# Re-laying the late part of the SBUF arena and prefetching pair 0's expert weights earlier

A Trainium2 kernel in raw Bass, reviewed for correctness before it was run.

## The reference

~~~python
import jax, jax.numpy as jnp
from jax import lax
import numpy as np
D_MODEL = 2048
BATCH = 1
SEQ = 256
DEPTH = 1
DEC_BATCH = 8
DEC_SEQ = 4
PAST_LEN = 1024
PAGE_SIZE = 128
HEAD_DIM = 128
N_MIX_HEADS = D_MODEL // HEAD_DIM
MEM_HEADS = 4
FOX_HEADS = (N_MIX_HEADS - MEM_HEADS) // 2
HGRN_HEADS = N_MIX_HEADS - MEM_HEADS - FOX_HEADS
FOX_W = FOX_HEADS * HEAD_DIM
HGRN_W = HGRN_HEADS * HEAD_DIM
MEM_W = MEM_HEADS * HEAD_DIM
MIX_W = FOX_W + HGRN_W + MEM_W
IN_W = 3 * FOX_W + FOX_HEADS + 4 * HGRN_W + MEM_W
MEM_TOKENS = 256
Q_BLOCK = 128
HGRN_CHUNK = 64
N_GROUPS = 4
EXPERTS_PER_GROUP = 8
N_EXPERTS = N_GROUPS * EXPERTS_PER_GROUP
EXPERT_FF = D_MODEL // 4
TOP_K = 2
MOE_BLOCK = 128
EPS = 1e-6
FOX_FORGET_BIAS = 2.0
kernel_name = 'hymba_fox_hgrn2_hier_moe_step'
def rms_norm(x, g):
    xf = x.astype(jnp.float32)
    y = xf * lax.rsqrt(jnp.mean(xf * xf, axis=-1, keepdims=True) + EPS)
    return (y * g.astype(jnp.float32)).astype(x.dtype)
def project(xn, w_in, b_f, g_fq, g_fk, lb, g_mq):
    B, L, _ = xn.shape
    sizes = (FOX_W, FOX_W, FOX_W, FOX_HEADS, HGRN_W, HGRN_W, HGRN_W, HGRN_W)
    cuts, acc = [], 0
    for s in sizes:
        acc += s
        cuts.append(acc)
    fq, fk, fv, ff, hq, hf, hi, hg, mq = jnp.split(xn @ w_in, cuts, axis=-1)
    heads = lambda t, n: t.reshape(B, L, n, HEAD_DIM)
    fox_q = rms_norm(heads(fq, FOX_HEADS), g_fq)
    fox_k = rms_norm(heads(fk, FOX_HEADS), g_fk)
    fox_v = heads(fv, FOX_HEADS)
    fox_logf = jax.nn.log_sigmoid((ff + b_f).astype(jnp.float32))
    z = heads(hf, HGRN_HEADS).astype(jnp.float32)
    hgrn_logf = jnp.logaddexp(jnp.log(lb), jnp.log1p(-lb) + jax.nn.log_sigmoid(z))
    hgrn_k = -jnp.expm1(hgrn_logf)
    hgrn_q = jax.nn.silu(heads(hq, HGRN_HEADS)) * HEAD_DIM ** -0.5
    hgrn_v = heads(hi, HGRN_HEADS)
    mem_q = rms_norm(heads(mq, MEM_HEADS), g_mq)
    return fox_q, fox_k, fox_v, fox_logf, hgrn_q, hgrn_k, hgrn_v, hgrn_logf, hg, mem_q
def fox_attend(q, k, v, c_q, c_k, q_pos, k_pos):
    s = jnp.einsum('bqhd,bkhd->bhqk', q, k).astype(jnp.float32) * HEAD_DIM ** -0.5
    s = s + (jnp.swapaxes(c_q, 1, 2)[..., :, None] - jnp.swapaxes(c_k, 1, 2)[..., None, :])
    s = jnp.where(k_pos[None, :] <= q_pos[:, None], s, -jnp.inf)
    p = jax.nn.softmax(s, axis=-1).astype(v.dtype)
    return jnp.einsum('bhqk,bkhd->bqhd', p, v)
def fox_prompt(q, k, v, logf):
    B, S, H, Dh = q.shape
    nb = S // Q_BLOCK
    c = jnp.cumsum(logf, axis=1)
    k_pos = jnp.arange(S)
    qb = jnp.moveaxis(q.reshape(B, nb, Q_BLOCK, H, Dh), 1, 0)
    cb = jnp.moveaxis(c.reshape(B, nb, Q_BLOCK, H), 1, 0)
    def block(args):
        i, q_i, c_i = args
        q_pos = i * Q_BLOCK + jnp.arange(Q_BLOCK)
        return fox_attend(q_i, k, v, c_i, c, q_pos, k_pos)
    o = lax.map(block, (jnp.arange(nb), qb, cb))
    return jnp.moveaxis(o, 0, 1).reshape(B, S, H, Dh)
def hgrn2_chunked(q, k, v, logf, S0):
    B, L, H, Dk = q.shape
    out_dtype, st_dtype = v.dtype, S0.dtype
    q, k, v, logf = (a.astype(jnp.float32) for a in (q, k, v, logf))
    C = HGRN_CHUNK if L % HGRN_CHUNK == 0 else L
    n = L // C
    to_chunks = lambda a: jnp.moveaxis(a.reshape(B, n, C, *a.shape[2:]), 1, 0)
    tri = jnp.tril(jnp.ones((C, C), bool))[None, :, :, None, None]
    def step(S, inp):
        qc, kc, vc, gc = inp
        b = jnp.cumsum(gc, axis=1)
        o_inter = jnp.einsum('bthk,bhkv->bthv', qc * jnp.exp(b), S)
        diff = b[:, :, None] - b[:, None, :]
        decay = jnp.exp(jnp.where(tri, diff, -jnp.inf))
        A = jnp.einsum('bthk,btshk,bshk->bhts', qc, decay, kc)
        o_intra = jnp.einsum('bhts,bshv->bthv', A, vc)
        b_last = b[:, -1]
        S_new = S * jnp.exp(b_last)[..., None] + jnp.einsum(
            'bshk,bshv->bhkv', kc * jnp.exp(b_last[:, None] - b), vc)
        return S_new, o_inter + o_intra
    S_fin, o = lax.scan(step, S0.astype(jnp.float32),
                        (to_chunks(q), to_chunks(k), to_chunks(v), to_chunks(logf)))
    o = jnp.moveaxis(o, 0, 1).reshape(B, L, H, -1)
    return o.astype(out_dtype), S_fin.astype(st_dtype)
def memory_kv(mem, g_mem, w_mkv, g_mk):
    B, M, _ = mem.shape
    mk, mv = jnp.split(rms_norm(mem, g_mem) @ w_mkv, 2, axis=-1)
    mk = rms_norm(mk.reshape(B, M, MEM_HEADS, HEAD_DIM), g_mk)
    return mk, mv.reshape(B, M, MEM_HEADS, HEAD_DIM)
def memory_attend(q, mk, mv):
    s = jnp.einsum('bqhd,bmhd->bhqm', q, mk).astype(jnp.float32) * HEAD_DIM ** -0.5
    p = jax.nn.softmax(s, axis=-1).astype(mv.dtype)
    return jnp.einsum('bhqm,bmhd->bqhd', p, mv)
def merge_heads(fox_o, hgrn_o, hg, mem_o, g_hn, w_out):
    B, L = fox_o.shape[:2]
    hgrn_o = rms_norm(hgrn_o, g_hn).reshape(B, L, HGRN_W) * jax.nn.silu(hg)
    cat = jnp.concatenate([fox_o.reshape(B, L, FOX_W), hgrn_o, mem_o.reshape(B, L, MEM_W)], axis=-1)
    return cat @ w_out
def expert_dispatch(x, expert, gate, w_gate, w_up, w_down):
    T, D = x.shape
    A = T * TOP_K
    n_blocks = -(-(A + N_EXPERTS * (MOE_BLOCK - 1)) // MOE_BLOCK)
    cap = n_blocks * MOE_BLOCK
    flat_e = expert.reshape(A)
    flat_t = jnp.repeat(jnp.arange(T, dtype=jnp.int32), TOP_K)
    flat_g = gate.reshape(A)
    order = jnp.argsort(flat_e)
    e_sorted = flat_e[order]
    counts = jnp.zeros((N_EXPERTS,), jnp.int32).at[flat_e].add(1)
    padded = (counts + MOE_BLOCK - 1) // MOE_BLOCK * MOE_BLOCK
    pad_start = jnp.cumsum(padded) - padded
    start = jnp.cumsum(counts) - counts
    dest = pad_start[e_sorted] + jnp.arange(A, dtype=jnp.int32) - start[e_sorted]
    slot_tok = jnp.full((cap,), T, jnp.int32).at[dest].set(flat_t[order])
    slot_gate = jnp.zeros((cap,), jnp.float32).at[dest].set(flat_g[order])
    block_first = jnp.arange(n_blocks, dtype=jnp.int32) * MOE_BLOCK
    block_e = jnp.minimum(jnp.searchsorted(jnp.cumsum(padded), block_first, side='right'), N_EXPERTS - 1)
    x_pad = jnp.concatenate([x, jnp.zeros((1, D), x.dtype)], axis=0)
    def run(args):
        e, tok = args
        xb = x_pad[tok]
        return (jax.nn.silu(xb @ w_gate[e]) * (xb @ w_up[e])) @ w_down[e]
    y = lax.map(run, (block_e, slot_tok.reshape(n_blocks, MOE_BLOCK))).reshape(cap, D)
    y = y * slot_gate[:, None].astype(y.dtype)
    return jnp.zeros((T + 1, D), y.dtype).at[slot_tok].add(y)[:T]
def hier_moe(xn, w_rg, b_rg, w_re, b_re, w_gate, w_up, w_down):
    B, L, D = xn.shape
    T = B * L
    x = xn.reshape(T, D)
    g_logits = (x @ w_rg + b_rg).astype(jnp.float32)
    g_sel = jnp.argmax(g_logits, axis=-1)
    g_prob = jnp.take_along_axis(jax.nn.softmax(g_logits, axis=-1), g_sel[:, None], axis=1)
    e_logits = (x @ w_re + b_re).astype(jnp.float32).reshape(T, N_GROUPS, EXPERTS_PER_GROUP)
    e_in = jnp.take_along_axis(e_logits, g_sel[:, None, None], axis=1)[:, 0]
    top_v, top_i = lax.top_k(e_in, TOP_K)
    gate = g_prob * jax.nn.softmax(top_v, axis=-1)
    expert = (g_sel[:, None] * EXPERTS_PER_GROUP + top_i).astype(jnp.int32)
    return expert_dispatch(x, expert, gate, w_gate, w_up, w_down).reshape(B, L, D)
def setup_inputs(seed: int = 0) -> dict:
    key = jax.random.key(seed)
    ks = iter(jax.random.split(key, 40))
    nrm = lambda shape, scale=1.0: jax.random.normal(next(ks), shape, jnp.float32) * scale
    gain = lambda shape: 1.0 + 0.02 * nrm(shape)
    n_pages = PAST_LEN // PAGE_SIZE
    n_used = DEC_BATCH * n_pages
    n_pool = n_used + max(1, n_used // 4)
    page_table = jax.random.permutation(next(ks), n_pool)[:n_used].reshape(DEC_BATCH, n_pages).astype(jnp.int32)
    return {
        'x_prompt': nrm((BATCH, SEQ, D_MODEL)),
        'x_sample': nrm((DEC_BATCH, DEC_SEQ, D_MODEL)),
        'cache_fox_k': nrm((DEPTH, n_pool, PAGE_SIZE, FOX_HEADS, HEAD_DIM)),
        'cache_fox_v': nrm((DEPTH, n_pool, PAGE_SIZE, FOX_HEADS, HEAD_DIM)),
        'cache_fox_logf': jax.nn.log_sigmoid(FOX_FORGET_BIAS + nrm((DEPTH, n_pool, PAGE_SIZE, FOX_HEADS))),
        'cache_mem_k': nrm((DEPTH, DEC_BATCH, MEM_TOKENS, MEM_HEADS, HEAD_DIM)),
        'cache_mem_v': nrm((DEPTH, DEC_BATCH, MEM_TOKENS, MEM_HEADS, HEAD_DIM)),
        'state_hgrn': nrm((DEPTH, DEC_BATCH, HGRN_HEADS, HEAD_DIM, HEAD_DIM), 0.5),
        'page_table': page_table,
        'mem_prompt': nrm((BATCH, MEM_TOKENS, D_MODEL)),
        'g_attn_norm': gain((DEPTH, D_MODEL)),
        'w_in': nrm((DEPTH, D_MODEL, IN_W), D_MODEL ** -0.5),
        'b_fox_f': FOX_FORGET_BIAS + 0.1 * nrm((DEPTH, FOX_HEADS)),
        'g_fox_q': gain((DEPTH, HEAD_DIM)),
        'g_fox_k': gain((DEPTH, HEAD_DIM)),
        'lb_logits': nrm((DEPTH + 1, HGRN_W), 0.1),
        'g_hgrn_out': gain((DEPTH, HEAD_DIM)),
        'g_mem_norm': gain((DEPTH, D_MODEL)),
        'w_mem_kv': nrm((DEPTH, D_MODEL, 2 * MEM_W), D_MODEL ** -0.5),
        'g_mem_q': gain((DEPTH, HEAD_DIM)),
        'g_mem_k': gain((DEPTH, HEAD_DIM)),
        'w_out': nrm((DEPTH, MIX_W, D_MODEL), MIX_W ** -0.5),
        'g_ffn_norm': gain((DEPTH, D_MODEL)),
        'w_router_group': nrm((DEPTH, D_MODEL, N_GROUPS), D_MODEL ** -0.5),
        'b_router_group': nrm((DEPTH, N_GROUPS), 0.01),
        'w_router_expert': nrm((DEPTH, D_MODEL, N_EXPERTS), D_MODEL ** -0.5),
        'b_router_expert': nrm((DEPTH, N_EXPERTS), 0.01),
        'w_gate_e': nrm((DEPTH, N_EXPERTS, D_MODEL, EXPERT_FF), D_MODEL ** -0.5),
        'w_up_e': nrm((DEPTH, N_EXPERTS, D_MODEL, EXPERT_FF), D_MODEL ** -0.5),
        'w_down_e': nrm((DEPTH, N_EXPERTS, EXPERT_FF, D_MODEL), EXPERT_FF ** -0.5),
    }
def reference(x_prompt, x_sample, cache_fox_k, cache_fox_v, cache_fox_logf, cache_mem_k, cache_mem_v,
              state_hgrn, page_table, mem_prompt, g_attn_norm, w_in, b_fox_f, g_fox_q, g_fox_k,
              lb_logits, g_hgrn_out, g_mem_norm, w_mem_kv, g_mem_q, g_mem_k, w_out, g_ffn_norm,
              w_router_group, b_router_group, w_router_expert, b_router_expert,
              w_gate_e, w_up_e, w_down_e):
    Bp = x_prompt.shape[0]
    Bd, L = x_sample.shape[:2]
    P = page_table.shape[1] * cache_fox_k.shape[2]
    lbs = jnp.cumsum(jax.nn.softmax(lb_logits.astype(jnp.float32), axis=0), axis=0)
    hp, hs = x_prompt, x_sample
    fkp, fvp, flp, hsp, mkp, mvp, fks, fvs, fls, hss = ([] for _ in range(10))
    for l in range(DEPTH):
        lb = lbs[l].reshape(HGRN_HEADS, HEAD_DIM)
        fq, fk, fv, flf, hq, hk, hv, hlf, hg, mq = project(
            rms_norm(hp, g_attn_norm[l]), w_in[l], b_fox_f[l], g_fox_q[l], g_fox_k[l], lb, g_mem_q[l])
        fox_o = fox_prompt(fq, fk, fv, flf)
        S0 = jnp.zeros((Bp, HGRN_HEADS, HEAD_DIM, HEAD_DIM), jnp.float32)
        hgrn_o, S_p = hgrn2_chunked(hq, hk, hv, hlf, S0)
        mk, mv = memory_kv(mem_prompt, g_mem_norm[l], w_mem_kv[l], g_mem_k[l])
        mem_o = memory_attend(mq, mk, mv)
        hp = hp + merge_heads(fox_o, hgrn_o, hg, mem_o, g_hgrn_out[l], w_out[l])
        hp = hp + hier_moe(rms_norm(hp, g_ffn_norm[l]), w_router_group[l], b_router_group[l],
                           w_router_expert[l], b_router_expert[l], w_gate_e[l], w_up_e[l], w_down_e[l])
        fkp.append(fk); fvp.append(fv); flp.append(flf); hsp.append(S_p); mkp.append(mk); mvp.append(mv)
        fq, fk, fv, flf, hq, hk, hv, hlf, hg, mq = project(
            rms_norm(hs, g_attn_norm[l]), w_in[l], b_fox_f[l], g_fox_q[l], g_fox_k[l], lb, g_mem_q[l])
        k_all = jnp.concatenate([cache_fox_k[l][page_table].reshape(Bd, P, FOX_HEADS, HEAD_DIM), fk], axis=1)
        v_all = jnp.concatenate([cache_fox_v[l][page_table].reshape(Bd, P, FOX_HEADS, HEAD_DIM), fv], axis=1)
        lf_past = cache_fox_logf[l][page_table].reshape(Bd, P, FOX_HEADS).astype(jnp.float32)
        c_all = jnp.cumsum(jnp.concatenate([lf_past, flf], axis=1), axis=1)
        c_all = c_all - c_all[:, -1:]
        fox_o = fox_attend(fq, k_all, v_all, c_all[:, P:], c_all, P + jnp.arange(L), jnp.arange(P + L))
        hgrn_o, S_s = hgrn2_chunked(hq, hk, hv, hlf, state_hgrn[l])
        mem_o = memory_attend(mq, cache_mem_k[l], cache_mem_v[l])
        hs = hs + merge_heads(fox_o, hgrn_o, hg, mem_o, g_hgrn_out[l], w_out[l])
        hs = hs + hier_moe(rms_norm(hs, g_ffn_norm[l]), w_router_group[l], b_router_group[l],
                           w_router_expert[l], b_router_expert[l], w_gate_e[l], w_up_e[l], w_down_e[l])
        fks.append(fk); fvs.append(fv); fls.append(flf); hss.append(S_s)
    return (hp, hs,
            jnp.stack(fkp), jnp.stack(fvp), jnp.stack(flp), jnp.stack(hsp), jnp.stack(mkp), jnp.stack(mvp),
            jnp.stack(fks), jnp.stack(fvs), jnp.stack(fls), jnp.stack(hss))
_drawn_inputs = setup_inputs
def setup_inputs(seed=0):
    import zlib
    import numpy as np
    out = dict(_drawn_inputs(seed))
    spreads = {}
    factors = {'g_fox_q': 14.61,
     'g_fox_k': 8.123,
     'g_hgrn_out': 11.51,
     'g_mem_norm': 2.795,
     'g_mem_q': 8.0,
     'g_mem_k': 2.946,
     'b_router_group': 28.227,
     'b_router_expert': 18.03,
     'g_ffn_norm': 3.879,
     'cache_fox_logf': 2.779}
    for name, (base, spread) in spreads.items():
        noise = np.random.default_rng([zlib.crc32(name.encode()), seed]).standard_normal(out[name].shape)
        drawn = base * np.exp(spread * noise) if base else spread * noise
        out[name] = __import__('jax').numpy.asarray(drawn.astype(out[name].dtype))
    for name, factor in factors.items():
        out[name] = (out[name] * factor).astype(out[name].dtype)
    return out
~~~

## The kernel before

This version passed the check below.

Parts that the change does not touch are left out, as marked.

~~~python
from contextlib import ExitStack
import concourse.bass as bass
from concourse import mybir
D = 2048
P = 128
KC = D // P
SEQ = 256
NB, NL = 8, 4
NS = NB * NL
T = SEQ + NS
TILES = [(0, P), (P, P), (SEQ, NS)]
MEM = 256
HF, HG, HM = 6, 6, 4
FW, MW = HF * P, HM * P
IN_W = 7 * FW + HF + MW
FF_COL = 3 * FW
NPG, PG = 8, 128
POOL = 80
PAST = NPG * PG
KEYS = PAST + NS
CH = 16
NCH = SEQ // CH
NE, NG, EPG = 32, 4, 8
FFW = 512
FB = FFW // P
EPS = 1e-6
SCALE = float(P) ** -0.5
NEG = -1.0e30
HQ, HFG, HI, HGT, FQ, FK, FV, MQ = 0, 6, 12, 18, 24, 30, 36, 42
NBLK = 46
NN = HF + HF + HM + HM + HG
SLOTS = 32
XQ = P // SLOTS
QUADS = NE // XQ
GROUPS = 6
FRONT = 4480
GPQ = GROUPS - 1
RING = 7
RING_DONE = [128 * QUADS] * 3 + [0] * 3
def build(nc, x_prompt, x_sample, cache_fox_k, cache_fox_v, cache_fox_logf, cache_mem_k, cache_mem_v,
# ... lines 41 to 46 left out
    ALU, ACT, AX = mybir.AluOpType, mybir.ActivationFunctionType, mybir.AxisListType
# ... lines 48 to 52 left out
    w_out_d = w_out[0].rearrange("(k p) n -> p k n", p=P)
    w_gate_r = w_gate_e[0].rearrange("e (q p k) n -> e q p k n", q=2, p=P)
    w_up_r = w_up_e[0].rearrange("e (q p k) n -> e q p k n", q=2, p=P)
    w_down_r = w_down_e[0].rearrange("e (q p k) n -> e q p k n", q=2, p=P)
# ... lines 57 to 65 left out
    with ctx:
        ctx.enter_context(nc.allow_non_contiguous_dma(reason="small vectors and column blocks"))
        def sb(name, shape, dt=f32):
            return ctx.enter_context(nc.sbuf_tensor(name, shape, dt))
        def sem(name):
            return ctx.enter_context(nc.semaphore(name))
# ... lines 72 to 91 left out
        G_ATT, G_MEM, G_FFN = cols[:, 0:KC], cols[:, KC:2 * KC], cols[:, 2 * KC:3 * KC]
# ... lines 93 to 106 left out
        RAW = 0
        CAT = RAW + NBLK * T
        MRAW = CAT + KC * T
        MTOK = MRAW + 8 * MEM
        TOK = MTOK + 2 * 1024
        WORK = TOK + 9 * FW
# ... lines 113 to 121 left out
        ktok, vtok = (view(TOK + n * 3 * FW, 3, FW) for n in range(2))
        xT = view(WORK, KC, T)
        wslot = [view(WORK + KC * T + n * KC * 384, KC, 384) for n in range(2)]
        w_ff = view(WORK + KC * T + 2 * KC * 384, KC, HF)
        WEND = WORK + KC * T + 2 * KC * 384 + KC * HF
        w_ff_strip = view(WEND - KC * HF, KC * HF + 32)
# ... lines 128 to 137 left out
        def in_front(rows, *dims):
            n = 1
            for d in dims:
                n *= d
            a = front[0:rows, front_at[0]:front_at[0] + n]
            front_at[0] += n
            assert front_at[0] <= FRONT
            if len(dims) == 2:
                return a.rearrange("p (a b) -> p a b", b=dims[1])
            if len(dims) == 3:
                return a.rearrange("p (a b c) -> p a b c", b=dims[1], c=dims[2])
            return a
        vpar = view(TOK, 2, 2, FW)
        vsam = view(TOK + 4 * FW, FW)[0:NS]
        states = view(TOK + 5 * FW, NCH, P)
        vmask = [view(TOK + 5 * FW + NCH * P + n * 4 * P, 4, P) for n in range(2)]
        ff_strips = view(TOK + 5 * FW + NCH * P, T)
        s_in = [view(MTOK + n * NB * P, NB, P) for n in range(2)]
        ktil = in_front(P, 3, P)
        parity = sb("parity", [P, 2])
        strip_sum = sb("strip_sum", [P, 32])
        probs = view(RAW, 2, SEQ)
        probsT = view(RAW + 2 * SEQ, 2, 2, P)
        kpage = [view(TOK + (6 + g) * FW, FW) for g in range(3)] + [view(RAW + 1024 + g * FW, FW) for g in range(5)]
        vpage = [[view(WORK + (4 + g) * FW, FW) for g in range(NPG)],
                 [view(MTOK + 5 * MEM + g * FW, FW) for g in range(6)] + [view(RAW + FV * T + g * FW, FW) for g in range(2)]]
        keysT = view(WORK + 12 * FW, HF, PAST)
        dprob = view(WORK + 12 * FW + HF * PAST, 256 + NS)
        same_row = view(WORK + 12 * FW + HF * PAST + 256 + NS, P)
        mk_in = view(MRAW, 2, MW)
        mv_in = view(MRAW + 2 * MW, 2, MW)
        mkeysT = view(MRAW + 4 * MW, HM, MEM)
        mprob = view(MRAW + 4 * MW + HM * MEM, MEM)
        dprobT = view(4864, 5, P)
        dout = view(4864 + 5 * P, FW + P)
        wo_slot = [view(o, KC, 256) for o in (RAW, WORK, WORK + 4096)]
        attnT = view(WORK + 9216, 2, T)
        h_tok = view(TOK, 3, D)
        UNIT = 4096
        LATE, LATE_END = 5 * UNIT, TOK
        HSC = TOK + 3 * D
        YT = HSC + 3 * D
        UNIT5 = YT + KC * T
        FREE = UNIT5 + UNIT
        UNIT_AT = (UNIT, 2 * UNIT, UNIT5, 0, 3 * UNIT, 4 * UNIT)
        whole = [view(o, UNIT) for o in UNIT_AT] + [front[:, 0:UNIT]]
        YB = (0, 1, 6, 7)
        def group_unit(g, x):
            if x < 2:
                return whole[(0, 1, 4)[(2 * g + x) % 3]]
            return whole[((2, 5), (3, 6))[x - 2][g % 2]]
        h_scaled = view(HSC, 3, D)
        def in_halves(a):
            return a.rearrange("t (q p k) -> t q k p", q=2, p=P)
        def by_half(a):
            return a.rearrange("t (q k p) -> t q k p", q=2, p=P)
        xgT = view(YT, KC, P)
        yslot = view(YT + KC * P, D)
        hT = view(FREE, FB, P)
        hS = view(FREE + FB * P, FFW)
        pick_tok = view(FREE + 2 * FB * P, 3, XQ, SLOTS)
        pick_gate = view(FREE + 2 * FB * P + 3 * P, 3, XQ, SLOTS)
        w_rt = view(FREE, KC, NG + NE)
        xgain = view(FREE + KC * (NG + NE), 2, T)
        gate_slot = view(FREE + 2 * FB * P + 6 * P, T)
        g_ffn_r = sb("g_ffn_r", [P, KC])
        def late(*dims):
            nonlocal LATE
            n = 1
            for d in dims:
                n *= d
            LATE += n
            assert LATE <= LATE_END
            return view(LATE - n, *dims)
        logits = late(3, NG + NE)
        b_rt = late(NG + NE)[0:1]
        rw = late(3, 2 * NE)
        gates = late(3, NE)
        choice = late(3, 2, NE)
        c1g = late(3, NE)
        slot_of = late(3, NE)
        iota1 = late(SLOTS)
        over = late(3, NE)
        chosen = over
        n_over = late(2)
        lgT = xgain[0:NG + NE, 0, :]
        ssq_part = late(3, KC)
        sq_out = late(P)
        b_all = late(NG + NE)
        overflow = sb("overflow", [P, 1], i32)
        g_xnT = view(YT, KC, T)
        g_hT = view(HSC, FB, T)
        gbc = view(HSC + FB * T, T)
        gcol = view(FREE, 3, P)
        g_hS = view(FREE + 3 * P, 2, T)
        wg_u = [whole[n].rearrange("p (k n) -> p k n", k=KC) for n in (0, 2)]
        wu_u = [whole[n].rearrange("p (k n) -> p k n", k=KC) for n in (1, 3)]
        wd_u = [whole[n].rearrange("p (k n) -> p k n", k=FB) for n in (4, 5)]
        PARTS = [(t, c) for t in range(3) for c in range(4)]
        LAST_PARTS = [(t, c) for c in range(4) for t in range(3)]
        GPARTS = [(u, t, c) for u in range(2) for t in range(3) for c in range(2)]
        NPART = len(PARTS)
        assert NPART == len(GPARTS)
        HTF = [(t, c, 4) for t in range(2) for c in range(0, KC, 4)] + [(2, 0, KC)]
        HT_FILLS = len(HTF)
# ... lines 243 to 270 left out
        PS = ctx.enter_context(nc.psum_tensor("PS", [P, 8, 512], f32))
# ... lines 272 to 311 left out
        x_again = sem("x_again")
        wo_filled = sem("wo_filled")
        wo_drained = sem("wo_drained")
        at_filled = sem("at_filled")
# ... lines 316 to 321 left out
        ht_drained = sem("ht_drained")
        lg_filled = sem("lg_filled")
        bias_filled = sem("bias_filled")
        lgT_set = bias_filled
# ... lines 326 to 328 left out
        unit_in = [sem(f"unit_in{n}") for n in range(6)]
        group_in = unit_in[0:3]
        moe_prep = sem("moe_prep")
        rank_filled = sem("rank_filled")
# ... lines 333 to 417 left out
        NORM = [(mem_tok_in[:, 0], P, 3), (mem_tok_in[:, 1], P, 4),
                (x_tok[:, 0], P, 0), (x_tok[:, 1], P, 1), (x_tok[:, 2], NS, 2)]
        FILLS = [(n, c, 4) for n in range(4) for c in range(0, KC, 4)] + [(4, 0, KC)]
# ... lines 421 to 423 left out
        NORMS = [(raw[:, FQ + h, :], T, 0) for h in range(HF)] + [(raw[:, FK + h, :], T, 1) for h in range(2)] + \
                [(mraw[:, h, :], MEM, 3) for h in range(HM)] + [(raw[:, FK + h, :], T, 1) for h in range(2, HF)]
        NA = len(NORMS)
        NORMS += [(cat[:, 6 + h, :], T, 4) for h in range(HG)]
        NB0 = len(NORMS)
        NORMS += [(raw[:, MQ + h, :], T, 2) for h in range(HM)]
        assert NN == len(NORMS) and NA == 16
        SUMS = [range(4 * q, 4 * q + 4) for q in range(4)] + [range(NA, NA + 4), range(NA + 4, NA + 6), range(NB0, NN)]
        SLOT = [n % 8 for n in range(NA)] + [0, 1, 2, 3, 4, 5] + [6, 7, 0, 1]
        STRIP = [n % 4 for n in range(NA)] + [0, 1, 2, 3, 0, 1] + [0, 1, 2, 3]
        ROW = [n // 4 for n in range(NA)] + [0, 0, 0, 0, 1, 1] + [2, 2, 2, 2]
        SPREAD = [range(4 * q, 4 * q + 4) for q in range(4)] + [range(n, n + 2) for n in (NB0, NB0 + 2, NA, NA + 2, NA + 4)]
# ... lines 436 to 440 left out
        TOKF = memory_fills(4) + memory_fills(0) + by_token_fills(ktok, FK)[0:2] + by_token_fills(vtok, FV) + by_token_fills(ktok, FK)[2:6]
        NTF = len(TOKF)
        TOKB = [6, 7] * 6 + [7] * 4
        KU = 14
# ... lines 445 to 453 left out
        UNITS = [(True, h, qb) for h in range(HF) for qb in range(2)] + \
                [(False, h, qb) for h in range(HM) for qb in range(2)]
        NU = len(UNITS)
# ... lines 457 to 459 left out
        ORDER = [3, 4, 5, 0, 1, 2]
        LAST = [FK + h for h in range(HF)] + [FV + h for h in range(HF)] + [MQ + h for h in range(HM)] + [HGT + h for h in range(HG)]
        NLAST = len(LAST)
        LAST0 = 8 + 4 * 6
        NFILL = LAST0 + NLAST
        STEP_AT = [(12, 14)] + [(n, k) for n in range(13, 18) for k in (4, 11)] + \
# ... lines 466 to 469 left out
        def _(sp):
# ... lines 471 to 526 left out
            sp.wait_ge(ptrow_in, 16)
            def load_key_page(b, g, first=False):
                page = sp.value_load(ptab_row[0:1, ds(b * NPG + g, 1)], min_val=0, max_val=POOL - 1)
                if not first:
                    sp.wait_ge(kt_filled, b * KU + (3 * (g // 2) + 3 - KU))
                sp.dma_start(kpage[g], k_pages[ds(page, 1)].rearrange("g t n -> t (g n)")).then_inc(k_in[g], 16)
            def load_mem_keys(b, first=False):
                if not first:
                    sp.wait_ge(kt_filled, b * KU)
                sp.dma_start(mk_in, cache_mem_k[0][ds(b, 1)].rearrange("b (a t) h d -> t (b a) (h d)", t=P)).then_inc(mk_loaded, 16)
# ... lines 537 to 558 left out
                sp.dma_start(h_tok[0:n, t, :], x_tok_d[t]).then_inc(x_again, 16)
            sp.dma_start(b_rt[:, 0:NG], b_router_group).then_inc(rt_in, 16)
            sp.dma_start(b_rt[:, NG:NG + NE], b_router_expert).then_inc(rt_in, 16)
            sp.dma_start(w_rt[:, :, 0:NG], w_rg_d).then_inc(rt_in, 16)
            sp.dma_start(w_rt[:, :, NG:NG + NE], w_re_d).then_inc(rt_in, 16)
            for n in range(3, 8):
                sp.wait_ge(wo_filled, 2 * (n - 2))
                sp.dma_start(wo_slot[n % 3], w_out_d[:, :, n * 256:(n + 1) * 256]).then_inc(wo_in[n % 3], 16)
            def load_unit(p, g, x):
                src = (w_gate_r, w_up_r, w_down_r)[g // 2]
                sp.dma_start(group_unit(g, x).rearrange("p (k n) -> p k n", n=src.shape[4]),
                             src[ds(p * XQ + x, 1), g % 2].rearrange("e p k n -> p (e k) n")).then_inc(group_in[g % 3], 16)
            def load_last_unit(x):
                sp.dma_start(group_unit(GROUPS - 1, x)[:, 0:D], w_down_q[(QUADS - 1) * XQ + x, 2]).then_inc(group_in[2], 16)
            def load_last_columns():
                for c in range(4):
                    cols = slice(c * 512, (c + 1) * 512)
                    for x in range(XQ):
                        sp.dma_start(group_unit(GROUPS - 1, x)[:, D + c * 512:D + (c + 1) * 512],
                                     w_down_q[(QUADS - 1) * XQ + x, 3, :, cols]).then_inc(last_in[c], 16)
            def ring_loads(p, last=False):
                for g in range(GROUPS):
                    for x in (0, 2, 3, 1):
                        if x == 1:
                            if g == 0:
                                sp.wait_ge(yst_filled, p * 4)
                            else:
                                sp.wait_ge(units_used, p * GPQ + g)
                        if last and g == GROUPS - 1:
                            load_last_unit(x)
                        else:
                            load_unit(p, g, x)
                if last:
                    load_last_columns()
            def load_first(g, x):
                sp.dma_start(group_unit(g, x).rearrange("p (k n) -> p k n", n=FFW), w_gate_r[x, g]).then_inc(group_in[g % 3], 16)
            for x in range(3):
                load_first(0, x)
            load_first(1, 3)
            sp.wait_ge(wo_filled, 14)
            load_first(0, 3)
            sp.wait_ge(h_added, 3 * KC)
            for x in (0, 2):
                load_first(1, x)
            sp.wait_ge(units_used, 1)
            load_unit(0, 1, 1)
            for g in range(2, GROUPS):
                for x in (0, 2, 3, 1):
                    if x == 1:
                        sp.wait_ge(units_used, g)
                    load_unit(0, g, x)
            with sp.Fori(0, QUADS - 2) as i:
                ring_loads(i + 1)
            ring_loads(QUADS - 1, True)
            def expert_loads(e, first=False):
                for c in range(2):
                    cols = slice(c * 256, (c + 1) * 256)
                    if not first:
                        sp.wait_ge(mg_filled, e * 4 + (2 * c - 2))
                    for q in range(2):
                        sp.dma_start(wg_u[c][:, 8 * q:8 * q + 8, :],
                                     w_gate_r[ds(e, 1), q, :, :, cols].rearrange("e p k n -> p (e k) n")).then_inc(unit_in[2 * c], 16)
                    if not first:
                        sp.wait_ge(mu_filled, e * 4 + (2 * c - 2))
                    for q in range(2):
                        sp.dma_start(wu_u[c][:, 8 * q:8 * q + 8, :],
                                     w_up_r[ds(e, 1), q, :, :, cols].rearrange("e p k n -> p (e k) n")).then_inc(unit_in[2 * c + 1], 16)
                for c in range(2):
                    cols = slice(c * 1024, (c + 1) * 1024)
                    if not first:
                        sp.wait_ge(md_filled, e * NPART + (6 * c - 5))
                    sp.dma_start(wd_u[c], w_down_d[ds(e, 1), :, :, cols].rearrange("e p k n -> p (e k) n")).then_inc(unit_in[4 + c], 16)
            sp.wait_ge(overflow_set, 1)
            n_past = sp.value_load(overflow[0:1, 0:1], min_val=0, max_val=2 * T)
            with sp.If(n_past > 0):
                sp.wait_ge(ht_filled, KC + HT_FILLS)
                expert_loads(0, True)
                with sp.Fori(0, NE - 1) as e:
                    expert_loads(e + 1)
                sp.wait_ge(part_added, (QUADS + NE) * NPART)
            for n, (t, c) in enumerate(LAST_PARTS):
                w = TILES[t][1]
# ... lines 641 to 741 left out
        def _(act):
# ... lines 743 to 960 left out
            for n in range(KC):
                act.wait_ge(wo_filled, n + 1)
                if n >= 2:
                    act.wait_ge(at_filled, n - 1)
                act.activation(attnT[:, n % 2, :], PS[:, n % 2, 0:T], ACT.Copy).then_inc(wo_drained, 1)
                if n >= 2:
                    block_squares(n - 2)
# ... lines 968 to 980 left out
            def pair_act(p, last=False):
# ... lines 982 to 985 left out
                act.wait_ge(g_filled, p + 1)
                act.activation(gate_slot[:, :], PS[:, 7, 0:T], ACT.Copy).then_inc(g_copied, 1)
                for n in range(4) if last else (0, 2):
                    act.wait_ge(yst_filled, p * 4 + (n + 1))
# ... lines 990 to 995 left out
            with act.If(n_past > 0):
                with act.Fori(0, NE) as e:
                    act.wait_ge(g_filled, e + (QUADS + 1))
                    act.activation(gbc[:, :], PS[:, 6, 0:T], ACT.Copy).then_inc(g_copied, 1)
                    for j in range(FB):
                        act.wait_ge(mg_filled, e * 4 + (j + 1))
                        act.wait_ge(hs_done, e * 4 + (j + 1))
                        act.activation(g_hS[:, j % 2, :], PS[:, j % 2, 0:T], ACT.Silu).then_inc(pair_silu, 1)
        @block.vector
        def _(dve):
# ... lines 1006 to 1071 left out
            S_OFF = [0, 64, 112, 144]
# ... lines 1073 to 1299 left out
            def block_gain(n):
                dve.wait_ge(ht_filled, n + 1)
                if n >= 2:
                    dve.wait_ge(lg_filled, n - 1)
                dve.tensor_scalar(xgain[:, n % 2, :], PS[:, 5 + n % 2, 0:T], G_FFN[:, n:n + 1], None, ALU.mult).then_inc(ht_drained, 1)
            dve.wait_ge(d_ot, NB)
# ... lines 1306 to 1319 left out
            block_gain(KC - 1)
            dve.wait_ge(lg_filled, KC)
            dve.tensor_copy(lgT, PS[0:NG + NE, 4, 0:T]).then_inc(lgT_set, 1)
            dve.wait_ge(h_ssq, 3 * KC)
# ... lines 1324 to 1326 left out
            dve.wait_ge(h_rstd, 3)
            dve.wait_ge(lg_filled, KC + 1)
            for t, (t0, w) in enumerate(TILES):
                ins = dve.scalar_tensor_tensor(out=logits[0:w, t, :], in0=PS[0:w, 7, 64 + t * 64:64 + t * 64 + NG + NE],
# ... lines 1331 to 1334 left out
            def bc(a, n):
                return a.to_broadcast([P, 3, n])
            first = rw[:, :, 40:48]
            for n in range(EPG):
                ins = dve.memset(first[:, :, n:n + 1], float(EPG - n))
            step(ins)
            def one_hot(out, x, m, tmp):
                n = x.shape[2]
                step(dve.tensor_reduce(m, x, AX.X, ALU.max))
                step(dve.tensor_tensor(out, x, bc(m, n), ALU.is_equal))
                step(dve.tensor_tensor(out, out, first[:, :, 0:n], ALU.mult))
                step(dve.tensor_reduce(tmp, out, AX.X, ALU.max))
                step(dve.tensor_tensor(out, out, bc(tmp, n), ALU.is_equal))
# ... lines 1348 to 1369 left out
            dve.wait_ge(rank_filled, 1)
            dve.tensor_copy(iota1, PS[:, 5, 128:128 + SLOTS])
            for t, (t0, w) in enumerate(TILES):
                ins = dve.tensor_tensor(slot_of[0:w, t, :], chosen[0:w, t, :], PS[0:w, 5, t * NE:(t + 1) * NE], ALU.mult)
# ... lines 1374 to 1388 left out
            def pick_pair(p):
                for t in range(3):
                    ins = dve.tensor_tensor(pick_tok[:, t, :, :], iota1.rearrange("p (a s) -> p a s", a=1).to_broadcast([P, XQ, SLOTS]),
                                            slot_of[:, t, ds(p * XQ, XQ)].rearrange("p (x a) -> p x a", a=1).to_broadcast([P, XQ, SLOTS]),
                                            ALU.is_equal)
                ins.then_inc(picked_set, 1)
            def gathered_out(p, parts=range(4)):
                for c in parts:
                    dve.wait_ge(xg_filled, p * 4 + (c + 1))
                    dve.tensor_tensor(xgT[:, 4 * c:4 * c + 4, :], PS[:, 2 + c, :].rearrange("p (c s) -> p c s", s=P),
                                      g_ffn_r[:, 4 * c:4 * c + 4].rearrange("p (c a) -> p c a", a=1).to_broadcast([P, 4, P]),
                                      ALU.mult).then_inc(xg_drained, 1)
            def pair_dve(p, first=False, last=False):
                if not first:
                    dve.wait_ge(g_filled, p)
                dve.wait_ge(picked_set, p + 1)
                for t in range(3):
                    ins = dve.tensor_tensor(pick_gate[:, t, :, :], pick_tok[:, t, :, :],
                                            gates[:, t, ds(p * XQ, XQ)].rearrange("p (x a) -> p x a", a=1).to_broadcast([P, XQ, SLOTS]), ALU.mult)
                ins.then_inc(pg_set, 1)
                if not last:
# ... lines 1410 to 1425 left out
            gate_values()
            step(dve.tensor_scalar(over, slot_of, float(SLOTS), None, ALU.is_gt))
            step(dve.tensor_reduce(n_over[:, 0:1], over.rearrange("p t e -> p (t e)"), AX.X, ALU.add))
            dve.tensor_tensor(over, over, gates, ALU.mult).then_inc(slots_set, 1)
# ... lines 1430 to 1432 left out
            gathered_out(0, range(1, 4))
            pair_dve(0, first=True)
            with dve.Fori(0, QUADS - 2) as i:
                pair_dve(i + 1)
# ... lines 1437 to 1439 left out
            with dve.If(n_past > 0):
# ... lines 1441 to 1450 left out
                with dve.Fori(0, NE) as e:
                    dve.wait_ge(g_filled, e + QUADS)
                    dve.tensor_copy(gcol[:, :, :], over[:, :, ds(e, 1)].to_broadcast([P, 3, P])).then_inc(gcol_set, 1)
                    dve.wait_ge(g_copied, e + (QUADS + 1))
                    for j in range(FB):
                        dve.wait_ge(mu_filled, e * 4 + (j + 1))
                        dve.wait_ge(pair_silu, e * 4 + (QUADS + j + 1))
# ... lines 1458 to 1467 left out
        def _(pe):
# ... lines 1469 to 1481 left out
            for f in range(8):
                tokens_transposed(f)
            def project(bank, w, rhs, wt, c, m=P, between=None):
                for k in range(KC):
                    last = pe.matmul(PS[0:m, bank, 0:w], wt[:, k, c:c + m], rhs[:, k, :], start=(k == 0), stop=(k == KC - 1))
                    if between is not None and k < KC - 1:
                        between(k)
                last.then_inc(blk_filled, 1)
# ... lines 1490 to 1518 left out
            with pe.Fori(0, 3) as g:
                for half in (1, 0):
                    pe.wait_ge(w_in_slot[half], g * 32 + (96 - 16 * half))
                    for n in range(3):
                        b = ORDER.index(3 * half + n)
                        pe.wait_ge(blk_drained, g * 6 + (8 + b + 1))
                        def between(k, b=b):
                            at = ({7: 0, 10: 1, 13: 2} if b == 1 else {3: 0, 7: 1, 11: 2, 13: 3}).get(k)
                            if b and at is not None and (at < 3 or b >= 4):
                                intra(g, 3 * (b - 1) + max(b - 4, 0) + at)
                        project(3 * half + n, T, xT, wslot[half], n * P, between=between)
# ... lines 1530 to 1604 left out
            SPREAD_DONE = [4, 8, 12, 16, 18, 20, 22, 24, 26]
# ... lines 1606 to 1679 left out
            def states_between(n, k):
                if n == 0 and 2 <= k < 14 and k % 2 == 0:
                    if k == 2:
                        pe.wait_ge(hg_done, 4)
                    values_by_token(k // 2 - 1)
                h = n - 1
                if k == 2 and 0 <= h < HG:
                    keys_by_token(h)
                if k == 6:
# ... lines 1689 to 1692 left out
                if 0 <= h < HG:
                    if k == 8:
                        inter_sample(h)
                    if k == 9:
                        sample_parts(h, 0)
                if 0 < h <= HG and k == 1:
                    sample_parts(h - 1, 1)
            def norms_between(n, k):
# ... lines 1701 to 1721 left out
            def units_between(n, k):
                at = (n, k)
                if n == 12 and 2 <= k <= 12 and k % 2 == 0:
                    tokens_out(6 + (k - 2) // 2)
                if n in (13, 14) and k in (1, 8):
                    tokens_out(12 + 2 * (n - 13) + k // 8)
                if at in ((13, 13), (14, 13), (16, 7)):
# ... lines 1729 to 1815 left out
            def decode_values(b):
# ... lines 1817 to 1821 left out
                for a in range(2):
                    for n, (c, w) in enumerate(((0, 512), (512, 256))):
                        for j in range(4):
                            pe.matmul(PS[strip(j), 6 + n, 0:w], dprobT[:, a, strip(j)], vpage[b % 2][2 * j + a][:, c:c + w],
                                      start=(a == 0), stop=(a == 1 and j // 2 != n))
                for j, (n, c, w) in enumerate(((0, 0, 256), (0, 256, 256), (1, 512, 128), (1, 640, 128))):
                    pe.matmul(PS[strip(j), 6 + n, c - 512 * n:c - 512 * n + w], dprobT[0:NS, 2, strip(0)], vtok[0:NS, 2, c:c + w],
# ... lines 1829 to 1858 left out
            def by_token(n):
# ... lines 1860 to 1862 left out
                for t, (t0, w) in enumerate(TILES):
                    last = pe.transpose(PS[0:w, 2 + n % 2, t * P:(t + 1) * P], attnT[:, n % 2, t0:t0 + w], ident[:, :])
                last.then_inc(at_filled, 1)
            def block_transposed(n):
# ... lines 1867 to 1872 left out
            def block_logits(n):
                pe.wait_ge(ht_drained, n + 1)
                last = pe.matmul(PS[0:NG + NE, 4, 0:T], w_rt[:, n, :], xgain[:, n % 2, :], start=(n == 0), stop=(n == KC - 1))
                last.then_inc(lg_filled, 1)
            pe.wait_ge(d_out, NB)
            for n in range(KC + 3):
                if n < KC:
# ... lines 1880 to 1882 left out
                    for k in range(KC):
                        c = (n % 2) * P
                        last = pe.matmul(PS[:, n % 2, 0:T], wo_slot[(n // 2) % 3][:, k, c:c + P], cat[:, k, :], start=(k == 0), stop=(k == KC - 1))
                    last.then_inc(wo_filled, 1)
                if n == 2:
                    pe.wait_ge(rt_in, 64)
# ... lines 1889 to 1896 left out
            for t, (t0, w) in enumerate(TILES):
                last = pe.transpose(PS[0:w, 7, 64 + t * 64:64 + t * 64 + NG + NE], lgT[:, t0:t0 + w], ident[0:NG + NE, 0:NG + NE])
            last.then_inc(lg_filled, 1)
            pe.wait_ge(moe_prep, 2)
            pe.matmul(PS[:, 5, 128:128 + SLOTS], ones[:, :], tri_le[:, 0:SLOTS], start=True, stop=True)
            for t, (t0, w) in enumerate(TILES):
                o = PS[0:w, 5, t * NE:(t + 1) * NE]
# ... lines 1904 to 1906 left out
            last.then_inc(rank_filled, 1)
            def gather(p, chunks):
                for c in chunks:
                    o = PS[:, 2 + c // 4, (c % 4) * P:(c % 4 + 1) * P]
                    for t in range(3):
                        last = pe.matmul(o, h_scaled[:, t, c * P:(c + 1) * P], pick_tok[:, t, :, :].rearrange("p x s -> p (x s)"),
                                         start=(t == 0), stop=(t == 2))
                    if c % 4 == 3:
                        last.then_inc(xg_filled, 1)
            def scatter(p, parts, last_pair=False):
                for n in parts:
                    t, c = (LAST_PARTS if last_pair else PARTS)[n]
                    if last_pair:
                        if t == 0:
                            pe.wait_ge(yst_act, p * 2 + (c + 1))
                    elif t == 0:
                        pe.wait_ge((yst_act, yst_dve)[c % 2], p * 2 + (c // 2 + 1))
                    if n >= 4:
                        pe.wait_ge(part_added, p * NPART + (n - 3))
                    t0, w = TILES[t]
                    pe.matmul(PS[0:w, 2 + n % 4, :], gate_slot[:, t0:t0 + w], yslot[:, c * 512:(c + 1) * 512],
                              start=True, stop=True).then_inc(part_filled, 1)
            def pair_pe(p, first=False, last_pair=False):
                if not first:
                    pe.wait_ge(xg_drained, p * 4 + 4)
                for which in range(2):
                    for q in range(2):
                        g = 2 * which + q
                        if first and g == 1:
                            gather(0, range(8, KC))
                        pe.wait_ge(group_in[g % 3], p * 128 + (64 * (g // 3) + 64))
                        for k in range(8):
                            kk = 8 * q + k
                            if first and which == 0 and k % 4 == 0:
                                pe.wait_ge(xg_drained, kk // 4 + 1)
                            for x in range(XQ):
                                wt = group_unit(g, x).rearrange("p (k n) -> p k n", n=FFW)
                                last = pe.matmul(PS[x * SLOTS:(x + 1) * SLOTS, which, :], xgT[:, kk, x * SLOTS:(x + 1) * SLOTS], wt[:, k, :],
                                                 start=(kk == 0), stop=(kk == KC - 1))
                        last.then_inc(units_used, 1)
                        if g == 0 and not first:
                            scatter(p - 1, range(NPART // 2, NPART))
                        if g == 2 and not last_pair:
                            pe.wait_ge(picked_set, p + 2)
                            if not first:
                                pe.wait_ge(part_added, p * NPART)
                            gather(p + 1, range(8))
                pe.wait_ge(pg_set, p + 1)
                for t, (t0, w) in enumerate(TILES):
                    last = pe.matmul(PS[:, 7, t0:t0 + w], pick_gate[0:w, t, :, :].rearrange("p x s -> p (x s)"), ident[0:w, 0:w],
                                     start=True, stop=True)
                last.then_inc(g_filled, 1)
                if not last_pair:
                    gather(p + 1, range(8, 12))
                pe.wait_ge(pair_h, p + 1)
                if first:
                    pe.wait_ge(overflow_set, 1)
                for k in range(FB):
                    if last_pair and k >= 2:
                        src = hS[:, k * P:(k + 1) * P]
                    else:
                        src = hS[:, :].rearrange("p (q f k) -> p q k f", q=2, k=2)[:, k // 2, k % 2, :]
                    last = pe.transpose(PS[:, 6, k * P:(k + 1) * P], src, ident[:, :])
                last.then_inc(ph_filled, 1)
                if not last_pair:
                    gather(p + 1, range(12, KC))
                pe.wait_ge(pair_hT, p + 1)
                pe.wait_ge(g_copied, p + 1)
                for q in range(FB - 1 if last_pair else FB):
                    g = 4 + q // 2
                    if q % 2 == 0:
                        pe.wait_ge(group_in[g % 3], p * 128 + 128)
                    for n in range(4):
                        for x in range(XQ):
                            wt = group_unit(g, x)[:, (q % 2) * D:(q % 2 + 1) * D]
                            last = pe.matmul(PS[x * SLOTS:(x + 1) * SLOTS, YB[n], :], hT[:, q, x * SLOTS:(x + 1) * SLOTS],
                                             wt[:, n * 512:(n + 1) * 512], start=(q == 0), stop=(q == FB - 1))
                        if q == FB - 1:
                            last.then_inc(yst_filled, 1)
                        elif q == 1 and n == 3:
                            last.then_inc(units_used, 1)
                if last_pair:
                    for n in range(4):
                        pe.wait_ge(last_in[n], LAST_IN0[n] + 64)
                        for x in range(XQ):
                            wt = group_unit(GROUPS - 1, x)[:, D:2 * D]
                            last = pe.matmul(PS[x * SLOTS:(x + 1) * SLOTS, YB[n], :], hT[:, FB - 1, x * SLOTS:(x + 1) * SLOTS],
                                             wt[:, n * 512:(n + 1) * 512], start=False, stop=True)
                        last.then_inc(yst_filled, 1)
                        if n:
# ... lines 1997 to 2012 left out
            with pe.If(n_past > 0):
# ... lines 2014 to 2021 left out
                with pe.Fori(0, NE) as e:
# ... lines 2023 to 2025 left out
                    last.then_inc(g_filled, 1)
                    for j in range(FB):
                        for which, wt, sem_filled in ((0, wg_u, mg_filled), (1, wu_u, mu_filled)):
                            if j % 2 == 0:
                                pe.wait_ge(unit_in[j + which], e * 32 + (RING_DONE[j + which] + 32))
# ... lines 2031 to 2034 left out
                            for k in range(KC):
                                last = pe.matmul(PS[:, 2 * which + j % 2, 0:T], wt[j // 2][:, k, (j % 2) * P:(j % 2 + 1) * P],
                                                 g_xnT[:, k, :], start=(k == 0), stop=(k == KC - 1))
                            last.then_inc(sem_filled, 1)
                    pe.wait_ge(pair_hT, e * 4 + (QUADS + 4))
                    for n, (u, t, c) in enumerate(GPARTS):
# ... lines 2041 to 2043 left out
                        t0, w = TILES[t]
                        for k in range(FB):
                            last = pe.matmul(PS[0:w, 4 + n % 2, :], g_hT[:, k, t0:t0 + w], wd_u[u][:, k, c * 512:(c + 1) * 512],
                                             start=(k == 0), stop=(k == FB - 1))
                        last.then_inc(md_filled, 1)
N_CONSTS = 29
G_STEPS = 42
N_ROWS_OUT = 8
_INS = ['x_prompt', 'x_sample', 'cache_fox_k', 'cache_fox_v', 'cache_fox_logf', 'cache_mem_k', 'cache_mem_v',
# ... lines 2053 to 2055 left out
_OUTS = [(1, 256, 2048), (8, 4, 2048), (1, 1, 256, 6, 128), (1, 1, 256, 6, 128), (1, 1, 256, 6), (1, 1, 6, 128, 128),
         (1, 1, 256, 4, 128), (1, 1, 256, 4, 128), (1, 8, 4, 6, 128), (1, 8, 4, 6, 128), (1, 8, 4, 6), (1, 8, 6, 128, 128)]
def kernel(**inputs):
# ... lines 2059 to 2064 left out
    for name in _INS:
        a = _np.ascontiguousarray(inputs[name])
        arrays[f"in_{name}_dram"] = a
        args.append(nc.dram_tensor(f"in_{name}_dram", a.shape, _mybir.dt.from_np(a.dtype), kind="ExternalInput").ap())
    for i, shape in enumerate(_OUTS):
        args.append(nc.dram_tensor(f"out_{i}_dram", shape, _mybir.dt.float32, kind="ExternalOutput").ap())
# ... lines 2071 to 2074 left out
~~~

## The change

The first pair of the expert ring had to wait for group 0 to finish before the unit for group 1, expert 1 could be fetched, because its home buffer `whole[0]` was still in use. The change gives that one unit a landing place of its own, `ahead`, over scratch that stays idle until pair 0's first results are written, so the load can start once the router logits are done. To make room, `UNIT5` and `YT` swap places, the two pick tables move behind `ahead`, `gate_slot` moves down, and `attnT` moves to the end of the work area. The load into `UNIT5` now waits for the output-projection slot that it overlaps.

~~~diff
--- before.py
+++ after.py
@@ -170,16 +170,17 @@
         mprob = view(MRAW + 4 * MW + HM * MEM, MEM)
         dprobT = view(4864, 5, P)
         dout = view(4864 + 5 * P, FW + P)
         wo_slot = [view(o, KC, 256) for o in (RAW, WORK, WORK + 4096)]
-        attnT = view(WORK + 9216, 2, T)
+        attnT = view(WORK + 16384, 2, T)
         h_tok = view(TOK, 3, D)
         UNIT = 4096
         LATE, LATE_END = 5 * UNIT, TOK
         HSC = TOK + 3 * D
-        YT = HSC + 3 * D
-        UNIT5 = YT + KC * T
-        FREE = UNIT5 + UNIT
+        UNIT5 = HSC + 3 * D
+        YT = UNIT5 + UNIT
+        FREE = YT + KC * T
+        PICKS = YT + KC * P + UNIT
         UNIT_AT = (UNIT, 2 * UNIT, UNIT5, 0, 3 * UNIT, 4 * UNIT)
         whole = [view(o, UNIT) for o in UNIT_AT] + [front[:, 0:UNIT]]
         YB = (0, 1, 6, 7)
         def group_unit(g, x):
@@ -194,13 +195,14 @@
         xgT = view(YT, KC, P)
         yslot = view(YT + KC * P, D)
         hT = view(FREE, FB, P)
         hS = view(FREE + FB * P, FFW)
-        pick_tok = view(FREE + 2 * FB * P, 3, XQ, SLOTS)
-        pick_gate = view(FREE + 2 * FB * P + 3 * P, 3, XQ, SLOTS)
+        pick_tok = view(PICKS, 3, XQ, SLOTS)
+        pick_gate = view(PICKS + 3 * P, 3, XQ, SLOTS)
+        ahead = view(YT + KC * P, UNIT)
         w_rt = view(FREE, KC, NG + NE)
         xgain = view(FREE + KC * (NG + NE), 2, T)
-        gate_slot = view(FREE + 2 * FB * P + 6 * P, T)
+        gate_slot = view(FREE + 2 * FB * P, T)
         g_ffn_r = sb("g_ffn_r", [P, KC])
         def late(*dims):
             nonlocal LATE
             n = 1
@@ -591,18 +593,21 @@
                 if last:
                     load_last_columns()
             def load_first(g, x):
                 sp.dma_start(group_unit(g, x).rearrange("p (k n) -> p k n", n=FFW), w_gate_r[x, g]).then_inc(group_in[g % 3], 16)
-            for x in range(3):
+            for x in range(2):
                 load_first(0, x)
             load_first(1, 3)
+            sp.wait_ge(wo_filled, 12)
+            load_first(0, 2)
             sp.wait_ge(wo_filled, 14)
             load_first(0, 3)
             sp.wait_ge(h_added, 3 * KC)
             for x in (0, 2):
                 load_first(1, x)
+            sp.wait_ge(lg_filled, KC + 1)
+            sp.dma_start(ahead.rearrange("p (k n) -> p k n", n=FFW), w_gate_r[1, 1]).then_inc(group_in[1], 16)
             sp.wait_ge(units_used, 1)
-            load_unit(0, 1, 1)
             for g in range(2, GROUPS):
                 for x in (0, 2, 3, 1):
                     if x == 1:
                         sp.wait_ge(units_used, g)
@@ -1939,9 +1944,10 @@
                             kk = 8 * q + k
                             if first and which == 0 and k % 4 == 0:
                                 pe.wait_ge(xg_drained, kk // 4 + 1)
                             for x in range(XQ):
-                                wt = group_unit(g, x).rearrange("p (k n) -> p k n", n=FFW)
+                                wt = ahead if first and (g, x) == (1, 1) else group_unit(g, x)
+                                wt = wt.rearrange("p (k n) -> p k n", n=FFW)
                                 last = pe.matmul(PS[x * SLOTS:(x + 1) * SLOTS, which, :], xgT[:, kk, x * SLOTS:(x + 1) * SLOTS], wt[:, k, :],
                                                  start=(kk == 0), stop=(kk == KC - 1))
                         last.then_inc(units_used, 1)
                         if g == 0 and not first:
~~~

## The check

The check is the build for the chip, then a run in the instruction-level simulator with its race detector on. The run must end, and the outputs must be finite and agree with the reference within bounds. The ways it can end:

A. it passes
B. a data race: two accesses to the same memory (SBUF, PSUM or DRAM) that nothing orders, a PSUM bank conflict among them
C. a semaphore race: a wait that different increments can meet, or an increment or clear that is not ordered with a wait and can change what the wait sees
D. deadlock or hang: instructions wait on each other for ever, whether the build finds the cycle, the simulator stops, or the run times out
E. NaN or inf turns up in an output or on the way
F. wrong values: finite, but they differ from the reference by more than the check allows
G. a read of memory that was never written or still holds another tile's data, or an access out of bounds
H. the build refuses the kernel: no space, an operand or instruction that the hardware rules do not allow, or a check of the builder such as low-precision accumulation
I. the chip stops the program with an error

## The review, before the run

The arena offsets come first, since the change is mostly addresses. `RAW`=0, `CAT`=13248, `MRAW`=17856, `MTOK`=19904, `TOK`=21952, `WORK`=28864, `WEND`=45856. After the change `HSC`=28096..34240, `UNIT5`=34240..38336 and `YT`=38336..42944. `FREE` stays at 42944 and `PICKS`=44480.

**`UNIT5` against the output projection.** `wo_slot[2]` is 32960..37056, so the new `UNIT5` overlaps it. PE reads `wo_slot[(n // 2) % 3]`, so slot 2 serves blocks 4, 5, 10 and 11. Its last read ends at `wo_filled` 12, and `sp.wait_ge(wo_filled, 12)` precedes `load_first(0, 2)`. The n=5 weight DMA was consumed by PE before that, so DMA after DMA is ordered too. `wo_slot[1]` ends at 32960 and is disjoint. The old decode pages and the head of `keysT` (38080) were finished before PE passed `pe.wait_ge(d_out, NB)`.

**`attnT`.** Its old place, 38080..38656, would have met the new `UNIT5` while still live. It is now 45248..45824, directly behind `pick_gate` (44864..45248) and inside the extent that `w_ff_strip` (to 45888) already needs. The visible earlier users, `wslot[1]` and `w_ff`, were read by PE long before `wo_filled` 1, on which ACT waits.

**`ahead`, 40384..44480.** It covers `yslot`, `w_rt` (42944..43520), `xgain` with `lgT` (43520..44096), `hT`, `hS` and `gate_slot` (43968..44256).
- Before the load: the readers of `w_rt`, `xgain` and `lgT` are the 16 logit matmuls and the `lgT` transposes on PE. The transposes make `lg_filled` 17, and SP waits for `KC + 1` = 17. The DVE writes of `xgain` reach PE through `ht_drained`.
- After the load: the gate result in PSUM bank 0 is complete only after group 1, so a SiLU result for `hS` cannot be valid before the reads of `ahead` end. `gate_slot` needs `g_filled` 1, `hT` needs `ph_filled`, and `yslot` needs `yst_filled`. All of these come later on PE.
- During its life: `xgT` ends exactly at 40384. `pick_tok` is written while `ahead` is live, and it now starts exactly at 44480.

**Contents.** The DMA reads `w_gate_r[1, 1]`, which is expert 1, half 1, as `load_unit(0, 1, 1)` did. PE substitutes `ahead` only for `first and (g, x) == (1, 1)`, with the same `(k n)` view. Later pairs use `group_unit`.

**Counts.** For pair 0, `group_in[0]` gets four increments of 16 from group 0. `group_in[1]` gets (1,3), (1,0), (1,2) and the `ahead` load, which is 64. PE waits for 64 on each. Group 4's loads on `group_in[1]` are issued only after `units_used` 3, so they cannot satisfy group 1's wait. `RING_DONE` still holds.

**Ring reuse.** After `units_used` 1, group 2 fills `whole[1]`, `whole[2]` and `whole[3]`, all last read by group 0. Its x=1 fill of `whole[4]` waits for `units_used` 2. Group 3 fills `whole[0]` after `units_used` 2; that buffer's last reader is now group 0, so this is safe.

**Deadlock.** `lg_filled` 17 needs `wo_in`, `rt_in` and the `h_tok` loads, all issued earlier by SP. SP's next wait, `units_used` 1, lies later on PE anyway. No cycle appears.

**Overflow branch.** `g_xnT` (38336..42944) is disjoint from `whole[2]`, `gcol` and `g_hT`. Its overlap with `xgT` and `yslot` has the same relative layout as before.

**Numerics, shapes, PSUM.** These are unchanged: same weights, same accumulation order, same banks. `attnT` and both pick tables are fully written before use.

The least trusted place is `ahead` over `hS`, `hT` and `gate_slot`. Some of the ACT and DVE lines around `pair_act` are not shown, and an early scratch write there, such as a table warm-up, would race with the new DMA. An unshown view in 45024..45824 is the second doubt. Nothing visible supports either.

A 0.87, B 0.06, C 0.01, D 0.01, E 0.01, F 0.02, G 0.01, H 0.01, I 0.00.

Forecast: A

## The result

The version passed the check. It also gave the right result on a Trainium2 chip.

## An earlier try

An earlier version of this change failed with a data race:

~~~text
RaceCondition: Single-core race (core 0)
WRITE(arena) without proper synchronization with prior op READ(arena) which is PE instruction #2939, but this WRITE is only synchronized with PE instructions through #2926. The current op is SDMA packets on HWDGE queue of SP (qSPDynamicHW) engines 0,1,2,3,4,5,6,7,8,9,10,11,12,13,14,15 (#143 on engine 0).
Prior Instruction I-7843 :  PE Matmult out=[dt.float32@PS_set:[[4096, 128], [1, 288]]] in=[dt.float32@arena_set+14688:[[45888, 128], [1, 288]], dt.float32@arena_set+34240:[[45888, 128], [1, 128]]] start_tensor_calc=False stop_tensor_calc=False tile_size=(128, 128) tile_position=(0, 0) 
Current Instruction I-481 :  SP DMACopy out=[dt.float32@arena_set+34240:[[45888, 128], [1, 4096]]] in=[dt.float32@in_w_gate_e_dram_set+2097152:[[4096, 128], [1, 4096]]] queue=qSPDynamicHW mode=Copy oob_is_err=True cce_op=AluOpType.bypass single_packet=False ant_dge_precooked=True  update:S[unit_in0]+=16
~~~

From that version to this one:

~~~diff
--- before.py
+++ after.py
@@ -165,19 +165,19 @@
         dprob = view(WORK + 12 * FW + HF * PAST, 256 + NS)
         same_row = view(WORK + 12 * FW + HF * PAST + 256 + NS, P)
         mk_in = view(MRAW, 2, MW)
         mv_in = view(MRAW + 2 * MW, 2, MW)
         mkeysT = view(MRAW + 4 * MW, HM, MEM)
         mprob = view(MRAW + 4 * MW + HM * MEM, MEM)
         dprobT = view(4864, 5, P)
         dout = view(4864 + 5 * P, FW + P)
         wo_slot = [view(o, KC, 256) for o in (RAW, WORK, WORK + 4096)]
-        attnT = view(WORK + 9216, 2, T)
+        attnT = view(WORK + 16384, 2, T)
         h_tok = view(TOK, 3, D)
         UNIT = 4096
         LATE, LATE_END = 5 * UNIT, TOK
         HSC = TOK + 3 * D
         UNIT5 = HSC + 3 * D
         YT = UNIT5 + UNIT
         FREE = YT + KC * T
         PICKS = YT + KC * P + UNIT
         UNIT_AT = (UNIT, 2 * UNIT, UNIT5, 0, 3 * UNIT, 4 * UNIT)
@@ -588,21 +588,23 @@
                                 sp.wait_ge(units_used, p * GPQ + g)
                         if last and g == GROUPS - 1:
                             load_last_unit(x)
                         else:
                             load_unit(p, g, x)
                 if last:
                     load_last_columns()
             def load_first(g, x):
                 sp.dma_start(group_unit(g, x).rearrange("p (k n) -> p k n", n=FFW), w_gate_r[x, g]).then_inc(group_in[g % 3], 16)
-            for x in range(3):
+            for x in range(2):
                 load_first(0, x)
             load_first(1, 3)
+            sp.wait_ge(wo_filled, 12)
+            load_first(0, 2)
             sp.wait_ge(wo_filled, 14)
             load_first(0, 3)
             sp.wait_ge(h_added, 3 * KC)
             for x in (0, 2):
                 load_first(1, x)
             sp.wait_ge(lg_filled, KC + 1)
             sp.dma_start(ahead.rearrange("p (k n) -> p k n", n=FFW), w_gate_r[1, 1]).then_inc(group_in[1], 16)
             sp.wait_ge(units_used, 1)
             for g in range(2, GROUPS):
~~~

## Which parts matter

Each of these was run through the same check:

- the change without its part at lines 174 to 174 (from `attnT = view(WORK + 9216, 2, T)`) of the kernel before: failed with a data race ("RaceCondition: Single-core race (core 0) / WRITE(arena) without proper synchronization with prior op READ(arena) which is PE instruction #2973, but this WRITE is only synchronized with PE instructions through #2972. The current op is SDMA packets on HWDGE queue of SP (qSPDynamicHW) engines 0,1,2,3,4,5,6,7,8,9,10,11,12,13,14,15 (#144 on engine 0). / Prior Instruction I-7887 :  PE Matmult wait:S[h_added]>=27 out=[dt.float32@PS_set+1024:[[4096, 128], [1, 128]]] in=[dt.float32@ident_set:[[128, 128], [1, 128]], dt.float32@arena_set+38080:[[45888, 128], [1, 12")
- the change without its part at lines 595 to 598 (from `for x in range(3):`) of the kernel before: failed with a data race ("RaceCondition: Single-core race (core 0) / WRITE(arena) without proper synchronization with prior op READ(arena) which is PE instruction #2939, but this WRITE is only synchronized with PE instructions through #2926. The current op is SDMA packets on HWDGE queue of SP (qSPDynamicHW) engines 0,1,2,3,4,5,6,7,8,9,10,11,12,13,14,15 (#143 on engine 0). / Prior Instruction I-7843 :  PE Matmult out=[dt.float32@PS_set:[[4096, 128], [1, 288]]] in=[dt.float32@arena_set+14688:[[45888, 128], [1, 288]], dt.float32@arena_set+34240:[[45888, 128], [1, 128]]] start_tensor")
- the change without its part at lines 603 to 604 (from `sp.wait_ge(units_used, 1)`) of the kernel before: gave wrong values ("output 0 (1, 256, 2048): relative error 2.269e+01 (under 2e-2 is asked for); farthest at (0, 27, 471): -6618.185546875 for -14.094793319702148 / output 1 (8, 4, 2048): relative error 1.993e+01 (under 2e-2 is asked for); farthest at (6, 3, 20): 3488.597412109375 for 9.869144439697266 / output 2 (1, 1, 256, 6, 128): relative error 1.567e-06 (under 2e-2 is asked for); farthest at (0, 0, 130, 3, 95): 25.290149688720703 for 25.290332794189453")

## Why

The move of `UNIT5` carries the most risk, and the runs decide it. `UNIT5` is now 34240..38336. It crosses `wo_slot[2]` (32960..37056) and the first 256 columns of the old `attnT` (38080..38656).

**`wo_slot[2]`.** PE reads `wo_slot[(n // 2) % 3]`, so slot 2 serves blocks 4, 5, 10 and 11. The last of these raises `wo_filled` to 12.

In the earlier try, the load of expert 2's unit stood in `for x in range(3):`. The last wait before it on the projection was the one in the weight loop for n=7, `sp.wait_ge(wo_filled, 2 * (n - 2))`, which is 10. Blocks 4 and 5 were covered and block 10 was not.

The tool message agrees. The matmul reads weights at 34240, which is 32960 + 5·256, with `cat` at 14688, which is 13248 + 5·288. That is k=5 of an even block, and the bank is 0. Since `wo_filled` 10 covers block 4, it is block 10. The line `sp.wait_ge(wo_filled, 12)` closes this. The run without that part gives the same race.

**`attnT`.** By address, the new place 45248..45824 starts where `pick_gate` ends. In the run with the old place, the unit load raced with a PE transpose that reads 38080, although the wait for 12 was present. Waiting for the weights does not cover the readers of the other overlapped view, so both parts are needed.

**`ahead`.** It covers 40384..44480, including `w_rt` and `xgain`/`lgT`. Sixteen logit blocks raise `lg_filled` to 16, and the last `lgT` transpose raises it to 17. `sp.wait_ge(lg_filled, KC + 1)` therefore puts the load after every PE read of those views. With a wait only on `h_added` the load could overwrite router weights still to be read; not run.

After the load, `act.wait_ge(g_filled, p + 1)` holds back `gate_slot` (43968..44256). PE raises `g_filled` only after pair 0's gate and up matmuls, and so after group 1's reads of `ahead`. The waits for `hS` are partly among the lines left out.

By address, the pick tables had to move. Their old place, 43968..44736, begins inside `ahead`, and `pick_pair` runs during its life. Leaving them there was not run.

**Load and read as a pair.** PE reads `ahead` only where `first and (g, x) == (1, 1)`. The run without the SP part put back `load_unit(0, 1, 1)`, which fills `whole[0]`, while PE still read `ahead`. It ran to the end with relative error 2.269e+01 on output 0. The fourth increment on `group_in[1]` still came, so nothing hung; PE multiplied by finite stale contents of the arena.

**Counts.** For group 1, `group_in[1]` receives (1,3), (1,0), (1,2) and the `ahead` load, 4·16 = 64, and PE waits for 64. Group 4 shares that semaphore, but its loads follow the wait for `units_used` 3, so they cannot fill the count early. The skill page on DMA warns of several transfers sharing a semaphore; here the wait asks for the full sum of all that have been issued.

The runs do not settle whether the `lg_filled` wait, the move of the pick tables or the move of `gate_slot` is each necessary by itself. The run without the SP part removes the wait and the load together.

## On a chip

This version was also run on a Trainium2 chip and gave the right result, so for that run little is left open. A simulator pass alone would leave real DMA timing untried: the skill page on DMA says the bytes have all landed only at the full count, and by the code PE waits for all 64 on `group_in[1]`. Nothing shown says how the chip's speed changed.

## The review in hindsight

The review was right. The step that decided it was to turn the printed views into numbers and intersect the new `UNIT5` with those that could still be live. It found `wo_slot[2]` at 32960..37056, listed blocks 4, 5, 10 and 11, and tied the last read to `wo_filled` 12. It also found that the old `attnT` at 38080..38656 "would have met the new `UNIT5` while still live". Those are the two races that the runs without these parts report. It checked too that the load and PE's substitution of `ahead` name the same expert and half; the wrong-values run breaks that pairing in the destination, by loading the same unit into `whole[0]`.

One step is softer than the rest. For `hS` it argues that "a SiLU result for `hS` cannot be valid before the reads of `ahead` end". That reasons from when a value would be meaningful, not from a wait; an early write would race whatever its value. The wait lies in lines left out, and the review did name this as its least trusted place, so the forecast was weighted sensibly.

## What to carry to other kernels

When views in a hand-laid arena move, intersect the new range of each moved view with every view still live at its first write or written before its last read, and find the last access of each overlap separately. Here one load needed a later wait for one overlapped view and a new address for another, and either part alone still raced. When a prefetch gets its own landing place, check that the load and the reader switch together: here, with the reader alone switched, the semaphore counts still balanced and the run ended with wrong values.
